# Steady-state expert-weight loads divided between the Sync and Activation DMA queues

A Trainium2 kernel in raw Bass, reviewed for correctness before it was run.

## The reference

~~~python
import jax, jax.numpy as jnp
from jax import lax
import numpy as np
D_MODEL = 2048
BATCH = 1
SEQ = 256
DEPTH = 1
GRID_W = 64
CTX_LEN = 256
HEAD_DIM = 128
NA_HEADS = 8
RET_HEADS = 8
NA_WIDTH = NA_HEADS * HEAD_DIM
RET_WIDTH = RET_HEADS * HEAD_DIM
MIX_WIDTH = NA_WIDTH + RET_WIDTH
WIN_ROWS = 8
WIN_COLS = 16
RET_CHUNK = 128
ROPE_BASE = 10000.0
N_EXPERTS = 16
EXPERT_FF = 1024
CAPACITY_FACTOR = 2
N_MOD = 6
EPS = 1e-6
NEG_INF = -1e30
KV_COLS = 2 * NA_WIDTH + 2 * RET_WIDTH
IN_COLS = KV_COLS + NA_WIDTH + 2 * RET_WIDTH
LAT_SPLITS = (NA_WIDTH, 2 * NA_WIDTH, 2 * NA_WIDTH + RET_WIDTH, KV_COLS, KV_COLS + NA_WIDTH, KV_COLS + NA_WIDTH + RET_WIDTH)
CTX_KV_SPLITS = (NA_WIDTH, 2 * NA_WIDTH, 2 * NA_WIDTH + RET_WIDTH)
CTX_Q_SPLITS = (NA_WIDTH, NA_WIDTH + RET_WIDTH)
kernel_name = 'hybrid_natten_retention_ecmoe_dit_block'
def rms_norm(x, w):
    xf = x.astype(jnp.float32)
    y = xf * lax.rsqrt(jnp.mean(xf * xf, axis=-1, keepdims=True) + EPS)
    return (y * w.astype(jnp.float32)).astype(x.dtype)
def modulate(h, shift, scale):
    return h * (1.0 + scale) + shift
def to_heads(x):
    b, l, w = x.shape
    return x.reshape(b, l, w // HEAD_DIM, HEAD_DIM).transpose(0, 2, 1, 3)
def from_heads(x):
    b, h, l, d = x.shape
    return x.transpose(0, 2, 1, 3).reshape(b, l, h * d)
def _rotate_pairs(x, ang):
    cos, sin = jnp.cos(ang), jnp.sin(ang)
    x1, x2 = jnp.split(x, 2, axis=-1)
    return jnp.concatenate([x1 * cos - x2 * sin, x2 * cos + x1 * sin], axis=-1)
def axial_rope(x, row_pos, col_pos):
    axis_dim = HEAD_DIM // 2
    inv_freq = ROPE_BASE ** (-jnp.arange(0, axis_dim, 2, dtype=jnp.float32) / axis_dim)
    ang_r = row_pos.astype(jnp.float32)[:, None] * inv_freq
    ang_c = col_pos.astype(jnp.float32)[:, None] * inv_freq
    xf = x.astype(jnp.float32)
    out = jnp.concatenate([_rotate_pairs(xf[..., :axis_dim], ang_r), _rotate_pairs(xf[..., axis_dim:], ang_c)], axis=-1)
    return out.astype(x.dtype)
def neighbourhood_attention(q, k, v, k_ctx, v_ctx, rpb, rows):
    b, h, l, dh = q.shape
    kh = min(WIN_ROWS, rows)
    kw = WIN_COLS
    scale = dh ** -0.5
    qg = q.reshape(b, h, rows, GRID_W, dh)
    kg = k.reshape(b, h, rows, GRID_W, dh)
    vg = v.reshape(b, h, rows, GRID_W, dh)
    r = jnp.arange(rows)
    row_start = jnp.clip(r - kh // 2, 0, rows - kh)
    key_rows = row_start[:, None] + jnp.arange(kh)[None, :]
    k_blk = kg[:, :, key_rows]
    v_blk = vg[:, :, key_rows]
    cq = jnp.arange(GRID_W)
    col_start = jnp.clip(cq - kw // 2, 0, GRID_W - kw)
    col_ok = (cq[None, :] >= col_start[:, None]) & (cq[None, :] < col_start[:, None] + kw)
    row_off = key_rows - r[:, None] + (WIN_ROWS - 1)
    col_off = jnp.clip(cq[None, :] - cq[:, None], -(kw - 1), kw - 1) + (WIN_COLS - 1)
    bias = rpb[:, row_off[:, None, :, None], col_off[None, :, None, :]]
    s_win = jnp.einsum('bhrcd,bhrikd->bhrcik', qg, k_blk).astype(jnp.float32) * scale + bias[None].astype(jnp.float32)
    s_win = jnp.where(col_ok[:, None, :], s_win, NEG_INF).reshape(b, h, rows, GRID_W, kh * GRID_W)
    s_ctx = jnp.einsum('bhrcd,bhnd->bhrcn', qg, k_ctx).astype(jnp.float32) * scale
    p = jax.nn.softmax(jnp.concatenate([s_win, s_ctx], axis=-1), axis=-1)
    p_win = p[..., :kh * GRID_W].reshape(b, h, rows, GRID_W, kh, GRID_W).astype(v.dtype)
    p_ctx = p[..., kh * GRID_W:].astype(v.dtype)
    out = jnp.einsum('bhrcik,bhrikd->bhrcd', p_win, v_blk) + jnp.einsum('bhrcn,bhnd->bhrcd', p_ctx, v_ctx)
    return out.reshape(b, h, l, dh)
def context_self_attention(q, k, v):
    s = jnp.einsum('bhnd,bhmd->bhnm', q, k).astype(jnp.float32) * HEAD_DIM ** -0.5
    p = jax.nn.softmax(s, axis=-1).astype(v.dtype)
    return jnp.einsum('bhnm,bhmd->bhnd', p, v)
def retention_chunkwise(q, k, v, log_gamma, state0):
    b, h, l, d = q.shape
    n = l // RET_CHUNK
    pos = jnp.arange(RET_CHUNK, dtype=jnp.float32)
    diff = pos[:, None] - pos[None, :]
    intra = jnp.where(diff >= 0, jnp.exp(log_gamma[:, None, None] * jnp.maximum(diff, 0.0)), 0.0)
    q_decay = jnp.exp(log_gamma[:, None] * (pos + 1.0))
    k_decay = jnp.exp(log_gamma[:, None] * (RET_CHUNK - 1.0 - pos))
    chunk_decay = jnp.exp(log_gamma * RET_CHUNK)[None, :, None, None]
    qc = q.astype(jnp.float32).reshape(b, h, n, RET_CHUNK, d)
    kc = k.astype(jnp.float32).reshape(b, h, n, RET_CHUNK, d)
    vc = v.astype(jnp.float32).reshape(b, h, n, RET_CHUNK, d)
    scores = jnp.einsum('bhnid,bhnjd->bhnij', qc, kc) * intra[None, :, None]
    inner = jnp.einsum('bhnij,bhnje->bhnie', scores, vc)
    chunk_kv = jnp.einsum('bhnjd,bhnje->nbhde', kc * k_decay[None, :, None, :, None], vc)
    def step(state, kv_n):
        return state * chunk_decay + kv_n, state
    _, prev_states = lax.scan(step, state0.astype(jnp.float32), chunk_kv)
    cross = jnp.einsum('bhnid,nbhde->bhnie', qc * q_decay[None, :, None, :, None], prev_states)
    return (inner + cross).reshape(b, h, l, d)
def context_state(k, v, log_gamma, reverse):
    l = k.shape[2]
    m = jnp.arange(l, dtype=jnp.float32)
    dist = m if reverse else (l - 1.0 - m)
    w = jnp.exp(log_gamma[:, None] * dist)
    return jnp.einsum('bhmd,bhme->bhde', k.astype(jnp.float32) * w[None, :, :, None], v.astype(jnp.float32))
def bidirectional_retention(q, k, v, lg_f, lg_b, s_f, s_b):
    fwd = retention_chunkwise(q, k, v, lg_f, s_f)
    bwd = jnp.flip(retention_chunkwise(jnp.flip(q, 2), jnp.flip(k, 2), jnp.flip(v, 2), lg_b, s_b), 2)
    return fwd + bwd
def retention_output(o, g, gn_w):
    mu = jnp.mean(o, axis=-1, keepdims=True)
    var = jnp.mean(jnp.square(o - mu), axis=-1, keepdims=True)
    o = from_heads((o - mu) * lax.rsqrt(var + EPS)) * gn_w.astype(jnp.float32)
    return o.astype(g.dtype) * jax.nn.silu(g)
def expert_choice_ffn(h, w_router, w_gate, w_up, w_down):
    b, n, d = h.shape
    cap = CAPACITY_FACTOR * n // N_EXPERTS
    logits = jnp.einsum('bnd,de->ben', h, w_router).astype(jnp.float32)
    affinity = jax.nn.softmax(logits, axis=1)
    gates, idx = lax.top_k(affinity, cap)
    xe = jax.vmap(lambda hb, ib: hb[ib])(h, idx)
    hid = jax.nn.silu(jnp.einsum('becd,edf->becf', xe, w_gate)) * jnp.einsum('becd,edf->becf', xe, w_up)
    ye = jnp.einsum('becf,efd->becd', hid, w_down) * gates[..., None].astype(h.dtype)
    def combine(idx_b, y_b):
        return jnp.zeros((n, d), y_b.dtype).at[idx_b.reshape(-1)].add(y_b.reshape(-1, d))
    return jax.vmap(combine)(idx, ye)
def setup_inputs(seed: int = 0) -> dict:
    key = jax.random.key(seed)
    ks = jax.random.split(key, 24)
    f32 = jnp.float32
    def nrm(k, shape, scale):
        return jax.random.normal(k, shape, f32) * scale
    gamma0 = 1.0 - 2.0 ** (-5.0 - jnp.arange(RET_HEADS, dtype=f32))
    decay_logit = jnp.log(gamma0) - jnp.log1p(-gamma0)
    return {
        'x': nrm(ks[0], (BATCH, SEQ, D_MODEL), 1.0),
        'c': nrm(ks[1], (BATCH, D_MODEL), 1.0),
        'ctx': nrm(ks[2], (BATCH, CTX_LEN, D_MODEL), 1.0),
        'c_ctx': nrm(ks[3], (D_MODEL,), 1.0),
        'w_mod': nrm(ks[4], (DEPTH, D_MODEL, N_MOD * D_MODEL), 0.5 * D_MODEL ** -0.5),
        'b_mod': nrm(ks[5], (DEPTH, N_MOD * D_MODEL), 0.02),
        'norm_mix_w': 1.0 + nrm(ks[6], (DEPTH, D_MODEL), 0.02),
        'norm_ffn_w': 1.0 + nrm(ks[7], (DEPTH, D_MODEL), 0.02),
        'w_in': nrm(ks[8], (DEPTH, D_MODEL, IN_COLS), D_MODEL ** -0.5),
        'na_rpb': nrm(ks[9], (DEPTH, NA_HEADS, 2 * WIN_ROWS - 1, 2 * WIN_COLS - 1), 0.1),
        'ret_decay_fwd': decay_logit[None] + nrm(ks[10], (DEPTH, RET_HEADS), 0.1),
        'ret_decay_bwd': decay_logit[None] + nrm(ks[11], (DEPTH, RET_HEADS), 0.1),
        'ret_gn_w': 1.0 + nrm(ks[12], (DEPTH, RET_WIDTH), 0.02),
        'w_out': nrm(ks[13], (DEPTH, MIX_WIDTH, D_MODEL), MIX_WIDTH ** -0.5),
        'w_router': nrm(ks[14], (DEPTH, D_MODEL, N_EXPERTS), D_MODEL ** -0.5),
        'w_gate': nrm(ks[15], (DEPTH, N_EXPERTS, D_MODEL, EXPERT_FF), D_MODEL ** -0.5),
        'w_up': nrm(ks[16], (DEPTH, N_EXPERTS, D_MODEL, EXPERT_FF), D_MODEL ** -0.5),
        'w_down': nrm(ks[17], (DEPTH, N_EXPERTS, EXPERT_FF, D_MODEL), EXPERT_FF ** -0.5),
        'final_norm_w': 1.0 + nrm(ks[18], (D_MODEL,), 0.02),
    }
def reference(x, c, ctx, c_ctx, w_mod, b_mod, norm_mix_w, norm_ffn_w, w_in, na_rpb, ret_decay_fwd, ret_decay_bwd, ret_gn_w, w_out, w_router, w_gate, w_up, w_down, final_norm_w):
    seq = x.shape[1]
    rows = seq // GRID_W
    t = jnp.arange(seq)
    row_pos, col_pos = t // GRID_W, t % GRID_W
    h_lat, h_ctx = x, ctx
    for layer in range(DEPTH):
        ctx_out = layer < DEPTH - 1
        mod_lat = jnp.split((jax.nn.silu(c) @ w_mod[layer] + b_mod[layer])[:, None, :], N_MOD, axis=-1)
        mod_ctx = jnp.split(jax.nn.silu(c_ctx) @ w_mod[layer] + b_mod[layer], N_MOD, axis=-1)
        lg_f = jax.nn.log_sigmoid(ret_decay_fwd[layer].astype(jnp.float32))
        lg_b = jax.nn.log_sigmoid(ret_decay_bwd[layer].astype(jnp.float32))
        u_lat = modulate(rms_norm(h_lat, norm_mix_w[layer]), mod_lat[0], mod_lat[1])
        u_ctx = modulate(rms_norm(h_ctx, norm_mix_w[layer]), mod_ctx[0], mod_ctx[1])
        k_na, v_na, k_ret, v_ret, q_na, q_ret, g_ret = jnp.split(u_lat @ w_in[layer], LAT_SPLITS, axis=-1)
        ck_na, cv_na, ck_ret, cv_ret = [to_heads(a) for a in jnp.split(u_ctx @ w_in[layer][:, :KV_COLS], CTX_KV_SPLITS, axis=-1)]
        ck_ret = ck_ret * HEAD_DIM ** -0.5
        s_f = context_state(ck_ret, cv_ret, lg_f, reverse=False)
        s_b = context_state(ck_ret, cv_ret, lg_b, reverse=True)
        na = neighbourhood_attention(to_heads(q_na), to_heads(k_na), to_heads(v_na), ck_na, cv_na, na_rpb[layer], rows)
        q_r = axial_rope(to_heads(q_ret), row_pos, col_pos)
        k_r = axial_rope(to_heads(k_ret), row_pos, col_pos) * HEAD_DIM ** -0.5
        ret = bidirectional_retention(q_r, k_r, to_heads(v_ret), lg_f, lg_b, s_f, s_b)
        mix_lat = jnp.concatenate([from_heads(na), retention_output(ret, g_ret, ret_gn_w[layer])], axis=-1) @ w_out[layer]
        if ctx_out:
            cq_na, cq_ret, cg_ret = jnp.split(u_ctx @ w_in[layer][:, KV_COLS:], CTX_Q_SPLITS, axis=-1)
            zero_state = jnp.zeros_like(s_f)
            na_c = context_self_attention(to_heads(cq_na), ck_na, cv_na)
            ret_c = bidirectional_retention(to_heads(cq_ret), ck_ret, cv_ret, lg_f, lg_b, zero_state, zero_state)
            mix_ctx = jnp.concatenate([from_heads(na_c), retention_output(ret_c, cg_ret, ret_gn_w[layer])], axis=-1) @ w_out[layer]
            h_ctx = h_ctx + mod_ctx[2] * mix_ctx
        h_lat = h_lat + mod_lat[2] * mix_lat
        u2_lat = modulate(rms_norm(h_lat, norm_ffn_w[layer]), mod_lat[3], mod_lat[4])
        h_lat = h_lat + mod_lat[5] * expert_choice_ffn(u2_lat, w_router[layer], w_gate[layer], w_up[layer], w_down[layer])
        if ctx_out:
            u2_ctx = modulate(rms_norm(h_ctx, norm_ffn_w[layer]), mod_ctx[3], mod_ctx[4])
            h_ctx = h_ctx + mod_ctx[5] * expert_choice_ffn(u2_ctx, w_router[layer], w_gate[layer], w_up[layer], w_down[layer])
    return rms_norm(h_lat, final_norm_w)
_drawn_inputs = setup_inputs
def setup_inputs(seed=0):
    import zlib
    import numpy as np
    out = dict(_drawn_inputs(seed))
    spreads = {}
    factors = {'b_mod': 3.121,
     'norm_mix_w': 8.0,
     'norm_ffn_w': 8.0,
     'na_rpb': 25.631,
     'ret_gn_w': 8.0,
     'final_norm_w': 8.061}
    for name, (base, spread) in spreads.items():
        noise = np.random.default_rng([zlib.crc32(name.encode()), seed]).standard_normal(out[name].shape)
        drawn = base * np.exp(spread * noise) if base else spread * noise
        out[name] = __import__('jax').numpy.asarray(drawn.astype(out[name].dtype))
    for name, factor in factors.items():
        out[name] = (out[name] * factor).astype(out[name].dtype)
    return out
~~~

## The kernel before

This version passed the check below.

Parts that the change does not touch are left out, as marked.

~~~python
from contextlib import ExitStack
import concourse.bass as bass
import numpy as np
from concourse import mybir
F32 = mybir.dt.float32
F32R = mybir.dt.float32r
BF16 = mybir.dt.bfloat16
ALU = mybir.AluOpType
ACT = mybir.ActivationFunctionType
AX_X = mybir.AxisListType.X
P = 128
D = 2048
KC = D // P
SEQ = 256
GRID_W = 64
HD = 128
NEG = -1e30
EPS = 1e-6
SCALE = HD ** -0.5
E = 16
FF = 1024
CAP = 32
FC = FF // P
COL = {"kn": 0, "vn": 1024, "kr": 2048, "vr": 3072, "qn": 4096, "qr": 5120, "gr": 6144}
BLOCKS = [(kind, g) for fam in (("kn", "qn", "vn"), ("kr", "qr", "vr", "gr")) for g in range(2) for kind in fam]
NB = len(BLOCKS)
NO = D // 512
MOD_BEFORE = 8
PAIRED = 2
MOD_STEPS = [(b, k) for b in (2, 3) for k in range(KC)] + [(4, k) for k in range(4, KC, 2)] + \
# ... lines 31 to 33 left out
MOD_AT = {step: (MOD_BEFORE + n // KC, n % KC) for n, step in enumerate(MOD_STEPS)}
ASIDE = 11
MOD_SUMS = {((b, k + 1) if k + 1 < KC else (b + 1, 0)): i for (b, k), (i, c) in MOD_AT.items() if c == KC - 1 and i != ASIDE}
MOD_SUMS[6, KC - 1] = ASIDE
MOD_FINISH = {((b, k + 1) if k + 1 < KC else (b + 1, 0)): i for (b, k), i in MOD_SUMS.items()}
AHEAD = 2
LAST = AHEAD + 1
CHUNKS = KC
MIX_FROM = 11
EARLY_MIX = KC - MIX_FROM
SPLIT, SPARE, EARLY, EXTRA = 3, 7, 9, 11
NA_BLOCKS = {3: 0, 6: 1}
RET_BLOCKS = {9: 0, 13: 1}
# ... lines 47 to 91 left out
def host_constants():
# ... lines 93 to 106 left out
    slots = np.tile(np.arange(1, CAP + 1), (P, 1))
    stack = np.tile(np.eye(CAP), (4, 1))
# ... lines 109 to 113 left out
    spread = np.concatenate([np.tile(ident[:, 32 * e:32 * e + 32], (1, 4)) for e in range(4)], 1)
# ... lines 115 to 126 left out
def build(nc, x, x_cols, cond, w_mod_a, w_mod_b, b_row, w_in, rpb, w_out,
          w_gate, w_up, w_down, w_down_last, fw, k_decay, k_small, k_late, out):
    es = ExitStack()
    def at(name, kib, shape, dt=F32):
        return nc.alloc_sbuf_tensor_at(name, [P, *shape], dt, offset=16512 + int(kib * 1024))
    ring = at("ring", 0, [8, 2048])
    ring_b = at("ring_b", 80, [2, 2048])
# ... lines 134 to 187 left out
    def more(name, shape, dt=F32):
        n = int(np.prod(shape)) * (2 if dt == BF16 else 4)
        t_ = at(name, pos[0], shape, dt)
        pos[0] += -(-n // 32) * 32 / 1024
        return t_
    pos[0] = -(-int(pos[0] * 1024) // 32) * 32 / 1024
    csT = more("csT", [KC, 32])
    cin = more("cin", [2, KC])
# ... lines 196 to 237 left out
    bank = [es.enter_context(nc.psum_tensor(f"bank{i}", [P, 512], F32)) for i in range(8)]
    def sem(name):
        return es.enter_context(nc.semaphore(name))
# ... lines 241 to 248 left out
    tok_in = [sem(f"tok_in{t}") for t in range(4)]
    ring_full = [sem(f"ring_full{i}") for i in range(12)]
    spare_full = sem("spare_full")
    early_full = sem("early_full")
# ... lines 253 to 283 left out
    down_begun = sem("down_begun")
    moe_used, gathered, xg_dve = sem("moe_used"), sem("gathered"), sem("xg_dve")
    gu_act, gu_dve, summed, silu_ok, hid_ok = sem("gu_act"), sem("gu_dve"), sem("summed"), sem("silu_ok"), sem("hid_ok")
    g_pe, g_ok, y_ok, comb, comb_add = sem("g_pe"), sem("g_ok"), sem("y_ok"), sem("comb"), sem("comb_add")
# ... lines 288 to 308 left out
    def wait_item(eng, item):
        n = item_at[item]
        eng.wait_ge(ring_full[slot[n]], fill[n])
    n_even = [sum((tiles_of(i) + 1) // 2 for i in range(b)) for b in range(NB + 1)]
    def wait_evacuated(eng, b, t):
# ... lines 314 to 333 left out
    ROPED = 2 * sum(1 for i in kq_blocks if BLOCKS[i][0][1] == "r")
    n_rope = {b: 2 * sum(1 for i in kq_blocks if i < b and BLOCKS[i][0][1] == "r") for b in kq_blocks}
    def wait_turned_read(eng, m):
        for b in kq_blocks:
            if n_kq[b] <= m < n_kq[b] + tiles_of(b):
                if BLOCKS[b][0][0] == "k":
                    eng.wait_ge(kq_dve, n_kk[b] + m - n_kq[b] + 1)
                else:
                    eng.wait_ge(kq_act, n_qq[b] + m - n_kq[b] + 1)
    moe_pairs = [2, 3] + sorted(range(2), key=lambda d: max(free_at[2 * d], free_at[2 * d + 1])) + [4, 5]
    RING = len(moe_pairs)
    def slot_buf(s):
# ... lines 346 to 348 left out
    def moe_item(g, ei, i):
        first = isinstance(g, int) and g == ei == 0
        if first and i == EARLY:
            return early[:, :], early_full, 16
        if first and i == SPARE:
            return spare[:, :], spare_full, 16
        n = ring_place(i) if first else i - 4
        d = moe_pairs[n % RING]
        return pair_buf(d), ring_full[2 * d], g * (16 * 8) + (fills[2 * d] + 16 * (2 * ei + n // RING + 1))
    def moe_parts(g, ei, i):
        if isinstance(g, int) and g == ei == 0 and i == SPLIT:
            return [(halves[s].rearrange("p (k c) -> p k c", k=2), half_full[s], 16) for s in range(2)]
        buf, full, count = moe_item(g, ei, i)
        return [(buf.rearrange("p (k c) -> p k c", k=4), full, count)]
    def pair_buf(d):
        both = ring[:, 2 * d:2 * d + 2, :] if d < 4 else (ring_b if d == 4 else ring_c)[:, :, :]
        return both.rearrange("p s c -> p (s c)")
    last_bank = (bank[5], bank[7])
    def is_final(g, ei):
        return isinstance(g, int) and g == ei == 3
    def comb_bank(g, ei, cb, t):
        return (bank[cb] if t else bank[6]) if is_final(g, ei) else bank[6 + t]
    def combine_waits(g, ei):
        return ei < 3 and not (isinstance(g, int) and g == 3 and ei == 2)
    OUT_PIECES = ((1, 0, 512), (1, 512, 1280), (1, 1280, D), (0, 1024, D))
    def mod_acc(i):
        return (tmp[:, 0:2, :] if i == ASIDE else part[:, :, :]).rearrange("p a n -> p (a n)")
    x_v = x[0].rearrange("(t p) d -> t p d", p=P)
    out_v = out[0].rearrange("(t p) d -> t p d", p=P)
    block = es.enter_context(nc.Block())
    @block.sync
    def _(sp):
        for j in range(4):
            sp.dma_start(xnT[:, 4 * j:4 * j + 4, :].rearrange("p k t -> p (k t)"), x_cols[j]).then_inc(tok_in[j], 16)
        for n, (kind, b, q) in enumerate(items):
            if fill[n] > 16:
                k0, b0, q0 = items[max(i for i in range(n) if slot[i] == slot[n])]
                if k0 == "mod" and b0 < MOD_BEFORE:
                    sp.wait_ge(mod_item_used, 4 * b0 + q0 + 1)
                elif k0 == "mod":
                    sp.wait_ge(mod_mac, KC * (b0 - MOD_BEFORE) + 2 * q0 + 2)
                else:
                    sp.wait_ge(lo_split, place(b0, 4 * q0 + 3) + 1)
            if kind == "mod" and b < MOD_BEFORE:
                src = w_mod_a[b, q]
            elif kind == "mod":
                src = w_mod_b[b - MOD_BEFORE, q]
            else:
                src = w_in[b, q] if b < NB else w_out[b - NB, q]
            sp.dma_start(slot_buf(slot[n]), src).then_inc(ring_full[slot[n]], 16)
        def expert_item(e, i, at_):
            d = moe_pairs[at_ % RING]
            src = (w_gate, w_up, w_down)[i // 4][bass.ds(e, 1), i % 4]
            sp.dma_start(pair_buf(d), src.rearrange("a p n -> (a p) n")).then_inc(ring_full[2 * d], 16)
        def last_down_item(j):
            s = 2 * moe_pairs[(4 + j // 2) % RING] + j % 2
            sp.dma_start(slot_buf(s), w_down_last[j]).then_inc(ring_full[s], 16)
        sp.wait_ge(chunk_used, CHUNKS * NB)
        sp.dma_start(early[:, :], w_down[0, EARLY - 8]).then_inc(early_full, 16)
        sp.wait_ge(ret_out, 8)
        sp.wait_ge(ret_gated, 2)
        ring_items = [i for i in range(18) if i not in (SPLIT, SPARE, EARLY, EXTRA)]
        for i in ring_items[:RING]:
            d = moe_pairs[ring_place(i)]
            if i == 2:
                sp.wait_ge(masks, 8)
                sp.dma_start(extra_a[:, :, :].rearrange("p a n -> p (a n)"), w_down[0, EXTRA - 8][:, 0:2048]).then_inc(extra_full, 16)
                sp.wait_ge(roped, ROPED)
                sp.wait_ge(ret_mix_a, 4)
                sp.wait_ge(a_ready, MOD_BEFORE + 1)
                sp.dma_start(extra_b[:, :, :].rearrange("p a n -> p (a n)"), w_down[0, EXTRA - 8][:, 2048:3584]).then_inc(extra_full, 16)
            if d < 2:
                for s in (2 * d, 2 * d + 1):
                    _, b0, q0 = items[max(n for n in range(n_items) if slot[n] == s)]
                    sp.wait_ge(lo_split, place(b0, 4 * q0 + 3) + 1)
            if d == 4:
                sp.wait_ge(chunk_used, CHUNKS * (NB + NO))
                sp.dma_start(extra_c[:, :], w_down[0, EXTRA - 8][:, 3584:4096]).then_inc(extra_full, 16)
                for s in range(2):
                    sp.dma_start(halves[s][:, :], w_gate[0, SPLIT][:, 2048 * s:2048 * s + 2048]).then_inc(half_full[s], 16)
            if d == 5:
                sp.wait_ge(r_pe, 1)
            expert_item(0, i, ring_place(i))
        sp.wait_ge(h_sq, 2 * NO)
        sp.wait_ge(r_pe, 1)
        sp.dma_start(spare[:, :], w_up[0, SPARE - 4]).then_inc(spare_full, 16)
        for n in ring_items[RING:]:
            sp.wait_ge(moe_used, ring_items[ring_place(n) - RING] + 1)
            expert_item(n // 12, n % 12, ring_place(n))
        with sp.Fori(0, E - 2) as e:
            for n in range(18, 30):
                sp.wait_ge(moe_used, e * 12 + (n - RING + 1))
                if n in (20, 24, 28):
                    sp.sem_inc(down_begun, 1)
                expert_item(e + n // 12, n % 12, n - 4)
        for i in range(6, 8):
            sp.wait_ge(moe_used, 12 * (E - 1) + i - RING + 1)
            expert_item(E - 1, i, i - 4)
        for j in range(8):
            if j % 2 == 0:
                sp.wait_ge(moe_used, 12 * (E - 1) + 8 + j // 2 - RING + 1)
            last_down_item(j)
            if j == 1:
                sp.dma_start(mrow[0:P:32, 1, :], fw.rearrange("(q n) -> q n", q=4)).then_inc(fw_in, 16)
        for i, (t, c0, c1) in enumerate(OUT_PIECES):
            sp.wait_ge(f_out, i + 1)
            sp.dma_start(out_v[t][:, c0:c1], h2n[:, t, c0:c1]).then_inc(out_done, 16)
        sp.wait_ge(out_done, 16 * (len(OUT_PIECES) + 1))
    @block.tensor
    def _(pe):
        mm = nc.tensor.matmul
        def mod_item(i, q):
            if i >= 2 and q == 0:
                pe.wait_ge(mod_add, i - 1)
            wait_item(pe, ("mod", i, q))
            w = slot_buf(slot[item_at["mod", i, q]]).rearrange("p (k c) -> p k c", k=4)
            for quad in range(4):
                last = mm(bank[6 + i % 2][32 * quad:32 * quad + 32, :], csT[:, 4 * q + quad, :],
                          w[:, quad, :], start=q == 0, stop=q == 3)
            last.then_inc(mod_item_used, 1)
        def mod_sums(i):
            if i < MOD_BEFORE:
                if i == 0:
                    pe.wait_ge(consts_in, 16)
                pe.wait_ge(part_act, i + 1)
                for j in range(4):
                    last = mm(bank[6 + i % 2][:, 2 * j:2 * j + 2], part[:, i % 2, P * j:P * j + P], sel, start=True, stop=True)
            else:
                pe.wait_ge(mod_mac, KC * (i - MOD_BEFORE + 1))
                pe.wait_ge(mod_add, i)
                acc = mod_acc(i)
                for half in range(2):
                    if (i - 4) // 2 in (2, 5):
                        quad = 2 * (i % 2) + half
                        last = mm(bank[7][32 * quad:32 * quad + 1, :], ones[:, 0:1], acc[:, 512 * half:512 * half + 512], start=True, stop=True)
                    else:
                        for i2 in range(4 * half, 4 * half + 4):
                            last = mm(bank[7][:, 2 * i2:2 * i2 + 2], acc[:, ffn_dims(i2)], ones[:, 0:2], start=True, stop=True)
            last.then_inc(mod_small, 1)
        def project(b, k, tiles=None):
            cidx = place(b, k)
            if b == 0:
                pe.wait_ge(ul_ok, k + 1)
            if b == NB and k < EARLY_MIX:
                pe.wait_ge(ml_ok, k + 1)
            elif b == NB:
                pe.wait_ge(ml_late, k - EARLY_MIX + 1)
            pe.wait_ge(lo_split, cidx + 1)
            wh, wl = whl[:, cidx % (AHEAD + 1), 0, :], whl[:, cidx % (AHEAD + 1), 1, :]
            hi, lo = (uh, ul) if b < NB else (mh, ml)
            for t in range(tiles_of(b)) if tiles is None else tiles:
                if k == 0 and before[b, t]:
                    wait_evacuated(pe, *before[b, t])
                ps = bank[bank_of(b, t)][:, :]
                cols = slice(P * t, P * t + P)
                if is_direct(b):
                    n = SEQ if BLOCKS[b][0] == "qn" else 2 * SEQ
                    to = ps[:, query_cols(b, t)] if BLOCKS[b][0] == "qn" else ps
                    shared = b == 1
                    mm(to, wh[:, cols], hi[:, k, 0:n], start=k == 0 and not (shared and t >= 2), stop=False)
                    mm(to, wl[:, cols], hi[:, k, 0:n], start=False, stop=False)
                    last = mm(to, wh[:, cols], lo[:, k, 0:n], start=False, stop=k == KC - 1 and not (shared and t < 2))
                else:
                    mm(ps, hi[:, k, cols], wh, start=k == 0, stop=False)
                    mm(ps, hi[:, k, cols], wl, start=False, stop=False)
                    last = mm(ps, lo[:, k, cols], wh, start=False, stop=k == KC - 1)
                if t == tiles_of(b) - 1:
# ... lines 516 to 734 left out
        def gather(g, j):
            for k in range(2 * j, 2 * j + 2):
                for t in range(2):
                    last = mm(bank[2 + j % 2][:, P * (k % 2):P * (k % 2) + P], h[:, t, ffn_dims(k)],
                              ohr[:, t, bass.ds(g * P, P)], start=t == 0, stop=t == 1)
            last.then_inc(gathered, 1)
        def combine(g, ei, cb):
# ... lines 742 to 744 left out
            for t in range(2):
                if not is_final(g, ei):
                    pe.wait_ge(comb_add, g * 32 + max(8 * ei + 2 * cb + t, 1))
                mm(comb_bank(g, ei, cb, t)[:, :], gcur[:, P * t:P * t + P], yy[:, cb, :],
# ... lines 749 to 752 left out
        def down_rows(g, ei):
            for j in range(4):
                if isinstance(g, int) and g == ei == 0 and 8 + j == EXTRA:
                    pe.wait_ge(extra_full, 48)
                    pieces = extra
# ... lines 758 to 761 left out
                for r in (2 * j, 2 * j + 1):
                    for cb in range(4):
                        quad = (r + cb) % 4
                        last = mm(bank[cb][32 * quad:32 * quad + 32, :], hT[:, r, :], pieces[4 * (r % 2) + cb],
                                  start=r < 4, stop=r >= 4)
                last.then_inc(moe_used, 1)
            if not combine_waits(g, ei):
                for cb in range(4):
                    combine(g, ei, cb)
        def down_columns(g, ei):
            for j in range(8):
                cb, r = j // 2, j % 2
                s = 2 * moe_pairs[(4 + j // 2) % RING] + j % 2
                pe.wait_ge(ring_full[s], 16 * 8 * g + fills[s] + 16 * (2 * ei + (4 + j // 2) // RING + 1) if j % 2 == 0 else fills[s] + 16)
                w = slot_buf(s).rearrange("p (k c) -> p k c", k=4)
                for kk in range(4):
                    last = mm(bank[cb][32 * kk:32 * kk + 32, :], hT[:, 4 * r + kk, :], w[:, kk, :],
                              start=r == 0, stop=r == 1)
                last.then_inc(moe_used, 1)
                if j in (2, 4):
                    combine(g, ei, cb - 1)
# ... lines 783 to 794 left out
        def expert(g, ei, down):
            first = isinstance(g, int) and g == ei == 0
            final = isinstance(g, int) and g == ei == 3
            if final:
                pe.wait_ge(comb_add, g * 32 + (8 * ei + 1))
            elif ei:
                if isinstance(g, int) and g == 0 and ei == 1:
                    keep_clock(10, 7)
                pe.wait_ge(y_ok, g * 16 + (4 * ei + 1))
            for m in range(2):
                for j in range(4):
# ... lines 806 to 818 left out
                    for half in range(2):
                        for kk in range(4):
                            last = mm(bank[2 * m + half][32 * kk:32 * kk + 32, :],
                                      xg[:, 4 * j + kk, CAP * ei:CAP * ei + CAP],
                                      parts[kk // of][0][:, kk % of, 512 * half:512 * half + 512],
                                      start=j == 0, stop=j == 3)
                    last.then_inc(moe_used, 1)
                    if ei and m == 0 and combine_waits(g, ei - 1):
                        combine(g, ei - 1, j)
# ... lines 828 to 842 left out
            if ei == 0:
# ... lines 844 to 851 left out
                pe.wait_ge(tg_ok, g + 1)
            if not final:
                spread_gates(g, ei)
            pe.wait_ge(gu_act, g * 8 + (2 * ei + 2))
# ... lines 856 to 864 left out
        for ei in range(4):
            expert(0, ei, down_rows)
        with pe.Fori(1, 3) as g:
            pe.wait_ge(y_ok, g * 16 + 1)
            for ei in range(4):
# ... lines 870 to 874 left out
    def _(act):
# ... lines 876 to 909 left out
        def evacuate(b):
            kind = BLOCKS[b][0][0]
            for t in range(0, tiles_of(b), 2):
                wait_projected(act, b, t)
                if is_direct(b):
# ... lines 915 to 918 left out
                    else:
                        a(qT[:, t, :], bank[bank_of(b, t)][:, query_cols(b, t)], ACT.Copy, scale=SCALE).then_inc(ev_act, 1)
                    continue
                if kind in "kq":
                    dst = tmp[:, stage_of(b, t), :]
# ... lines 924 to 938 left out
        def query_tile(b, t):
            act.wait_ge(kq_turned, n_kq[b] + t + 1)
            src = bank[6 + (n_kq[b] + t) % 2][:, :].rearrange("p (h n) -> p h n", h=4)
            a(qT[:, :, P * t:P * t + P], src, ACT.Copy, scale=SCALE).then_inc(kq_act, 1)
        def na_exponent(g, u):
            n = 8 * g + u
# ... lines 945 to 947 left out
        def na_keep(g, u):
            act.wait_ge(na_turned, 8 * g + u + 1)
            src = bank[6][:, :].rearrange("p (k n) -> p k n", k=4)
            a(pT[:, (u // 2) % 2, :, P * (u % 2):P * (u % 2) + P], src, ACT.Copy).then_inc(na_pt, 1)
        def na_mixed(g, u):
            hn = 4 * g + u // 2
# ... lines 954 to 964 left out
        def ret_keep(g, hh):
            n = 4 * g + hh
            act.wait_ge(ret_out, n + 1)
            if hh == 0 and g:
                act.wait_ge(ret_turned, 1)
            src = bank[6 + hh % 2][:, 0:SEQ].rearrange("p (t e) -> p t e", t=2)
            a(pb[:, :, P * hh:P * hh + P], src, ACT.Copy).then_inc(ret_kept, 1)
        def ret_mixed(g, half):
            act.wait_ge(ret_turned, g + 1)
# ... lines 974 to 1022 left out
            prev = b - 1
            for k in range(KC):
                if k == 0 and 0 <= prev < NB:
                    evacuate(prev)
                    if prev in RET_BLOCKS:
                        ret_keep(RET_BLOCKS[prev], 3)
                if prev in RET_BLOCKS and k == 9:
                    ret_mixed(RET_BLOCKS[prev], 0)
                    ret_mixed(RET_BLOCKS[prev], 1)
                if b == NB - 1 and k >= MIX_FROM:
                    mix_upper(k - MIX_FROM)
                if CHUNKS * b + k + AHEAD < CHUNKS * (NB + NO):
                    ahead(CHUNKS * b + k + AHEAD)
                if b == 2 and k == 6:
                    decay_logs()
                if b == 2 and k == 1:
                    act.dma_start(bias[:, :, :, :].rearrange("p h s c -> p (h s c)"),
                                  rpb.rearrange("p h s c -> p (h s c)")).then_inc(bias_in, 16)
                if b == 3 and k == 1:
                    act.dma_start(decay[:, :], k_decay).then_inc(decay_in, 16)
                if prev in kq_blocks and BLOCKS[prev][0][0] == "q" and 4 <= k < 6:
                    query_tile(prev, k - 4)
                if b in NA_BLOCKS:
                    g = NA_BLOCKS[b]
                    if 4 <= k < 12:
                        na_exponent(g, k - 4)
                    if 6 <= k < 14:
                        na_keep(g, k - 6)
                    if 7 <= k < 15 and k % 2 == 0:
                        na_mixed(g, k - 7)
                if b + 1 in RET_BLOCKS and k == 12:
                    gamma_powers(4 * RET_BLOCKS[b + 1])
                if b in RET_BLOCKS:
                    g = RET_BLOCKS[b]
                    if k in (2, 5, 8):
                        gamma_powers(4 * g + 1 + (k - 2) // 3)
                    if k in (6, 9, 12):
                        ret_keep(g, (k - 6) // 3)
                if prev in RET_BLOCKS and k == 2:
                    act.wait_ge(ev_dve, n_even[prev] + 1)
                    act.wait_ge(ev_act, n_even[prev] + 1)
                    a(gg[:, :, :], gg[:, :, :], ACT.Silu).then_inc(gate_act, 1)
                if b == NB and k == 2:
                    act.wait_ge(chunk_used, CHUNKS * NB)
                    for t in range(2):
                        act.dma_start(h[:, t, :], x_v[t]).then_inc(h_in, 16)
                if b == NB + 1 and k == 5:
                    act.wait_ge(ret_turned, 2)
                    act.dma_start(spread[:, :, :], k_late[:, 0:512].rearrange("p (e m) -> p e m", e=4)).then_inc(late_in, 16)
                    act.dma_start(tri[:, :], k_late[:, 512:640]).then_inc(late_in, 16)
                if b > NB and k == 5:
                    keep_stream(b - NB - 1)
                if b > NB and k in (3, 4):
                    cb, t = b - 1 - NB, k - 3
                    act.wait_ge(h_ready, 2 * cb + t + 1)
                    a(tmp[:, t, :], h[:, t, 512 * cb:512 * cb + 512], ACT.Square,
                      accum_out=ss[:, 4 * t + cb:4 * t + cb + 1]).then_inc(h_sq, 1)
        for t in range(2):
            act.wait_ge(h_ready, 2 * NO - 1 + t)
            a(tmp[:, t, :], h[:, t, 1536:2048], ACT.Square, accum_out=ss[:, 4 * t + 3:4 * t + 4]).then_inc(h_sq, 1)
        keep_stream(NO - 1)
        a(psumm[:, 0:1], mhalf[:, 0:1], ACT.Exp)
        act.wait_ge(r_dve, 1)
        a(aff[:, :, :], aff[:, :, :], ACT.Exp).then_inc(r_act, 1)
        def keep_half(g, ei, m):
            act.wait_ge(moe_used, g * 48 + (12 * ei + 4 * m + 4))
            if m == 0:
                act.wait_ge(summed, g * 4 + (ei + 1))
            a(gup[:, 2 * m, :], bank[2 * m][:, :], ACT.Copy).then_inc(gu_act, 1)
        def gate_silu(g, ei):
            act.wait_ge(hid_ok, g * 4 + (ei + 1))
            a(sgate[:, :, :], bank[4][:, 0:SEQ].rearrange("p (f n) -> p f n", f=FC), ACT.Silu).then_inc(silu_ok, 1)
        def group(g):
            act.wait_ge(og_pe, g + 1)
            a(tg[:, :], bank[5][:, SEQ:2 * SEQ], ACT.Copy).then_inc(tg_ok, 1)
            for ei in range(4):
                keep_half(g, ei, 0)
                if isinstance(g, int) and g == ei == 3:
                    act.wait_ge(gate_sum, 1)
                    gate_silu(g, ei)
                    keep_half(g, ei, 1)
                else:
                    keep_half(g, ei, 1)
                    act.wait_ge(summed, g * 4 + (ei + 2))
                    gate_silu(g, ei)
        with act.Fori(0, 3) as g:
            group(g)
        group(3)
        for i in range(8):
            cb, t = i // 2, i % 2
            if cb == 3:
                act.wait_ge(comb, E * 8 - 8 + i + 2)
                src = last_bank[t][:, :]
            else:
                act.wait_ge(comb_add, E * 8 - 8 + i + 2)
                src = h[:, t, 512 * cb:512 * cb + 512]
            a(tmp[:, t, :], src, ACT.Square, accum_out=ss[:, 4 * t + cb:4 * t + cb + 1]).then_inc(f_sq_a, 1)
            if i >= 1:
                act.wait_ge(f_sq_a, i)
        act.wait_ge(f_pre, 6)
        act.wait_ge(f_rstd, 1)
        a(h2n[:, 0, 0:1024], h2n[:, 0, 0:1024], ACT.Copy, scale=rs[:, 0:1]).then_inc(f_out_a, 1)
        act.wait_ge(f_out_a, 1)
        act.dma_start(out_v[0][:, 0:1024], h2n[:, 0, 0:1024]).then_inc(out_done, 16)
    @block.vector
    def _(dve):
        v = nc.vector
        links = [0]
        def link(ins):
            links[0] += 1
            ins.then_inc(dve_link, 1)
            dve.wait_ge(dve_link, links[0])
        for j in range(4):
            dve.wait_ge(squares, j + 1)
            link(v.tensor_tensor(sq[:, j, 0:1024], sq[:, j, 0:1024], sq[:, j, 1024:2048], ALU.add))
            v.tensor_tensor(stat[:, j, :], sq[:, j, 0:512], sq[:, j, 512:1024], ALU.add).then_inc(folded, 1)
        dve.wait_ge(token_sq, 4)
        v.tensor_scalar(rs[:, 4:8], bank[5][:, 0:4], 1.0 / D, EPS, ALU.mult, ALU.add).then_inc(mean_sq, 1)
        dve.wait_ge(consts_in, 16)
        dve.wait_ge(rstd_ok, 1)
        for t in range(4):
            last = v.tensor_scalar(diag[:, P * t:P * t + P], ident, rs[:, t:t + 1], None, ALU.mult)
        last.then_inc(diag_ok, 1)
        dve.wait_ge(rstd_pe, 1)
        v.tensor_copy(rstd_b, bank[4][:, :]).then_inc(rstd_kept, 1)
        dve.wait_ge(rstd_kept, 1)
        def normalize(k):
            v.tensor_tensor(xnT[:, k, :], xnT[:, k, :], rstd_b, ALU.mult).then_inc(normed, 1)
        def decay_logs(last):
            if last:
                dve.wait_ge(lg_act, 1)
                link(v.tensor_scalar(lg[:, 0, :], decs, 0.0, None, ALU.min))
                v.tensor_tensor(lg[:, 3, :], lg[:, 0, :], lg[:, 2, :], ALU.subtract).then_inc(lg_dve, 1)
            else:
                link(v.tensor_scalar(lg[:, 3, :], decs, -1.0, None, ALU.mult))
                v.tensor_tensor(lg[:, 0, :], lg[:, 3, :], decs, ALU.max).then_inc(lg_dve, 1)
        def mod_finish(i):
            dve.wait_ge(mod_small, i + 1)
            m = (i - 4) // 2
            if i < MOD_BEFORE:
                for mi in range(2):
                    last = v.tensor_tensor(modc[:, mi, 2 * i:2 * i + 2, :],
                                           bank[6 + i % 2][:, 4 * mi:4 * mi + 4].rearrange("p (k c) -> p k c", c=2),
                                           bcol[:, mi, 2 * i:2 * i + 2].unsqueeze(2).broadcast_to([P, 2, 2]), ALU.add)
                last.then_inc(mod_add, 1)
            elif m in (2, 5):
                if i == MOD_BEFORE:
                    dve.wait_ge(rows_in, 32)
                for half in range(2):
                    r = 32 * (2 * (i % 2) + half)
                    last = v.tensor_tensor(mrow[r:r + 1, m // 3, :], mrow[r:r + 1, m // 3, :], bank[7][r:r + 1, :], ALU.add)
                last.then_inc(mod_add, 1)
            else:
                mi = m - 1
                k0 = 8 * (i % 2)
                v.tensor_tensor(modc[:, mi, k0:k0 + 8, :], bank[7][:, 0:16].rearrange("p (k c) -> p k c", c=2),
                                bcol[:, mi, k0:k0 + 8].unsqueeze(2).broadcast_to([P, 8, 2]), ALU.add).then_inc(mod_add, 1)
        def mod_multiply(i, k):
            if k == 0:
                dve.wait_ge(mod_small, i - 1 if i in (ASIDE, ASIDE + 1) else i)
            if k % 2 == 0:
# ... lines 1184 to 1207 left out
        def evacuate(b):
            kind = BLOCKS[b][0][0]
            for t in range(1, tiles_of(b), 2):
                wait_projected(dve, b, t)
                if is_direct(b):
# ... lines 1213 to 1216 left out
                    else:
                        v.tensor_scalar(qT[:, t, :], bank[bank_of(b, t)][:, query_cols(b, t)], SCALE, None, ALU.mult).then_inc(ev_dve, 1)
                    continue
                if kind in "kq":
                    dst = tmp[:, stage_of(b, t), :]
# ... lines 1222 to 1234 left out
        def key_tile(b, i):
            t = turn_order(b)[i]
            dve.wait_ge(kq_turned, n_kq[b] + i + 1)
            src = bank[6 + (n_kq[b] + i) % 2][:, :].rearrange("p (h n) -> p h n", h=4)
            v.tensor_copy(kT[:, :, P * t:P * t + P], src).then_inc(kq_dve, 1)
        def na_bias(g, u):
            n = 8 * g + u
# ... lines 1242 to 1307 left out
        def keep_stream(cb):
            dve.wait_ge(h_turned, cb + 1)
            if cb == 0:
                dve.wait_ge(ml_late, MIX_FROM)
            src = bank[1 if cb == NO - 1 else 7][:, :].rearrange("p (k n) -> p k n", k=2)
            v.tensor_copy(hTT[:, 4 * cb + 2:4 * cb + 4, :], src).then_inc(ht_dve, 1)
        def residual(cb):
            b = NB + cb
# ... lines 1316 to 1474 left out
        def down_rows(g, ei):
            dve.wait_ge(m5_kept, 4)
            dve.wait_ge(moe_used, g * 48 + (12 * ei + 12))
            for cb in range(4):
                weighted(cb)
            into_acc = not isinstance(g, int)
            if into_acc:
                dve.wait_ge(acc_zero, 1)
            for cb in range(4):
                scattered(g, ei, cb, into_acc)
        def down_columns(g, ei):
            for cb in range(4):
                dve.wait_ge(moe_used, g * 48 + (12 * ei + 2 * cb + 10))
                weighted(cb)
                if cb < 2:
                    scattered(g, ei, cb)
            scattered(g, ei, 2)
        def tokens_of(g):
# ... lines 1493 to 1498 left out
            for t in range(2):
                last = v.tensor_tensor(oha[:, t, :].rearrange("p (e s) -> p e s", e=4),
                                       oh[t][:, bass.ds(g * P, P)].rearrange("p (e s) -> p e s", e=4),
                                       aff[:, t, bass.ds(g * 4, 4)].unsqueeze(2).broadcast_to([P, 4, CAP]), ALU.mult)
            last.then_inc(og_ok, 1)
        def expert(g, ei, down):
            def keep_half(m):
                dve.wait_ge(moe_used, g * 48 + (12 * ei + 4 * m + 4))
                if m == 0:
                    dve.wait_ge(summed, g * 4 + (ei + 1))
                v.tensor_copy(gup[:, 2 * m + 1, :], bank[2 * m + 1][:, :]).then_inc(gu_dve, 1)
            final = isinstance(g, int) and g == ei == 3
            keep_half(0)
            if not final:
                keep_half(1)
            dve.wait_ge(g_pe, g * 4 + (ei + 1))
# ... lines 1515 to 1522 left out
            down(g, ei)
        with dve.Fori(0, 3) as g:
            tokens_of(g)
            for ei in range(4):
# ... lines 1527 to 1547 left out
    def _(pool):
# ... lines 1549 to 1624 left out
        pool.wait_ge(rstd_ok, 2)
        pool.wait_ge(moe_used, SPLIT + 1)
        for cb in range(4):
            row_on_all(m5[:, 512 * cb:512 * cb + 512], 1, cb).then_inc(m5_kept, 1)
            pool.wait_ge(m5_kept, cb + 1)
        pool.wait_ge(moe_used, EARLY + 1)
        gp.memset(acc[:, :, :], 0.0).then_inc(acc_zero, 1)
        pool.wait_ge(fw_in, 16)
        pool.wait_ge(acc_zero, 1)
        pool.wait_ge(moe_used, EXTRA + 1)
        for cb in range(4):
            row_on_all(fwb[:, 512 * cb:512 * cb + 512], 1, cb).then_inc(fw_kept, 1)
# ... lines 1637 to 1647 left out
def kernel(**inputs):
    import concourse.bacc as bacc
    from concourse.bass_utils import run_bass_kernel_spmd
    def cols(a):
# ... lines 1652 to 1665 left out
    small = [consts["small"], cols(b_mod[0]), cols(b_mod[1]), cols(b_mod[3]), cols(b_mod[4]),
             cols(inputs["norm_mix_w"]), cols(inputs["norm_ffn_w"]), cols(inputs["ret_gn_w"]),
             mine(inputs["ret_decay_fwd"], 8), mine(inputs["ret_decay_bwd"], 8), consts["turn"], router]
    last_down = np.asarray(inputs["w_down"])[0, E - 1]
    tokens = np.concatenate([np.asarray(inputs["x"])[0], np.asarray(inputs["ctx"])[0]], 0)
    arrays = {
# ... lines 1672 to 1681 left out
        "w_out": tiles(np.stack([w_out[512 * q:512 * q + 512, 512 * j:512 * j + 512] for j in range(NO) for q in range(4)]), (NO, 4)),
        "w_gate": wide_items(inputs["w_gate"]), "w_up": wide_items(inputs["w_up"]), "w_down": wide_items(inputs["w_down"]),
        "w_down_last": tiles(np.stack([last_down[512 * r:512 * r + 512, 512 * j:512 * j + 512]
                                       for j in range(4) for r in range(2)]), (8,)), "fw": inputs["final_norm_w"],
# ... lines 1686 to 1689 left out
    for name, a in arrays.items():
        a = np.ascontiguousarray(a)
        feeds[f"in_{name}"] = a
        args.append(nc.dram_tensor(f"in_{name}", a.shape, mybir.dt.from_np(a.dtype), kind="ExternalInput").ap())
    args.append(nc.dram_tensor("out_0", (1, SEQ, D), F32, kind="ExternalOutput").ap())
# ... lines 1695 to 1698 left out
~~~

## The change

The loads that refill the six-pair expert-weight ring were all issued by the Sync engine, one wait and one DMA at a time. The change keeps the even-numbered items on Sync and issues the odd-numbered ones from the Activation engine through a helper, `next_item`, placed among that engine's copies and SiLU work. Each moved load keeps its source block, its ring pair, its full-semaphore and its `moe_used` threshold. Group 0 is taken out of the Activation loop so that the first expert, which has its own load code, can be skipped at build time.

~~~diff
--- before.py
+++ after.py
@@ -436,8 +436,10 @@
             sp.wait_ge(moe_used, ring_items[ring_place(n) - RING] + 1)
             expert_item(n // 12, n % 12, ring_place(n))
         with sp.Fori(0, E - 2) as e:
             for n in range(18, 30):
+                if n % 2:
+                    continue
                 sp.wait_ge(moe_used, e * 12 + (n - RING + 1))
                 if n in (20, 24, 28):
                     sp.sem_inc(down_begun, 1)
                 expert_item(e + n // 12, n % 12, n - 4)
@@ -1094,19 +1096,34 @@
             a(sgate[:, :, :], bank[4][:, 0:SEQ].rearrange("p (f n) -> p f n", f=FC), ACT.Silu).then_inc(silu_ok, 1)
         def group(g):
             act.wait_ge(og_pe, g + 1)
             a(tg[:, :], bank[5][:, SEQ:2 * SEQ], ACT.Copy).then_inc(tg_ok, 1)
+            def next_item(ei, n):
+                x = g * 4 + ei
+                if isinstance(g, int) and not 1 <= x <= E - 2:
+                    return
+                act.wait_ge(moe_used, g * 48 + (12 * ei + n - 17))
+                src = (w_gate, w_up, w_down)[n % 12 // 4][bass.ds(g * 4 + (ei - 1 + n // 12), 1), n % 4]
+                d = moe_pairs[(n - 4) % RING]
+                act.dma_start(pair_buf(d), src.rearrange("a p n -> (a p) n")).then_inc(ring_full[2 * d], 16)
             for ei in range(4):
+                next_item(ei, 19)
                 keep_half(g, ei, 0)
+                next_item(ei, 21)
+                next_item(ei, 23)
                 if isinstance(g, int) and g == ei == 3:
                     act.wait_ge(gate_sum, 1)
                     gate_silu(g, ei)
                     keep_half(g, ei, 1)
                 else:
                     keep_half(g, ei, 1)
+                    next_item(ei, 25)
                     act.wait_ge(summed, g * 4 + (ei + 2))
                     gate_silu(g, ei)
-        with act.Fori(0, 3) as g:
+                next_item(ei, 27)
+                next_item(ei, 29)
+        group(0)
+        with act.Fori(1, 3) as g:
             group(g)
         group(3)
         for i in range(8):
             cb, t = i // 2, i % 2
~~~

## The check

The check is the build for the chip, then a run in the instruction-level simulator with its race detector on. The run must end, and the outputs must be finite and agree with the reference within bounds. The ways it can end:

A. it passes
B. a data race: two accesses to the same memory (SBUF, PSUM or DRAM) that nothing orders, a PSUM bank conflict among them
C. a semaphore race: a wait that different increments can meet, or an increment or clear that is not ordered with a wait and can change what the wait sees
D. deadlock or hang: instructions wait on each other for ever, whether the build finds the cycle, the simulator stops, or the run times out
E. NaN or inf turns up in an output or on the way
F. wrong values: finite, but they differ from the reference by more than the check allows
G. a read of memory that was never written or still holds another tile's data, or an access out of bounds
H. the build refuses the kernel: no space, an operand or instruction that the hardware rules do not allow, or a check of the builder such as low-precision accumulation
I. the chip stops the program with an error

## The review, before the run

**Index and count equivalence (safe).** Write x = 4g + ei and e = x − 1.
- The Sync wait was `e * 12 + (n - RING + 1)` with RING = 6, so 12e + n − 5. The new wait, `g * 48 + (12 * ei + n - 17)`, is 12x + n − 17, the same number.
- The expert index `g * 4 + (ei - 1 + n // 12)` equals e + n // 12.
- The pair `moe_pairs[(n - 4) % RING]` is unchanged.
- Sync's 14 trips are e = 0..13. The new code covers x = 1..3 in `group(0)`, 4..11 in the loop and 12..14 in `group(3)`. Nothing is lost or doubled.

**Ring semaphores and buffers (safe).** RING is even, so even n always fall on ring places 0, 2, 4 and odd n on 1, 3, 5. In steady state each `ring_full[2 * d]` has one issuing queue. At the hand-overs from and to Sync, the new issuer waits on `moe_used`. The tensor engine raises that only after waiting for the previous fill and reading it. Fills of one pair are therefore ordered, and no wait can be met by a foreign increment.

**`down_begun` (safe).** Its increments sit at n = 20, 24 and 28, all even, so Sync still performs them at the same thresholds.

**Shapes, dtypes, numerics (safe).** The DMA has the same form as `expert_item`. The Activation queue already issues plain loads, and results do not depend on the issuer.

**Order inside the Activation stream (doubtful).** An in-order engine now carries loads that the tensor engine needs, behind waits that the tensor engine must satisfy. For one expert:
- n = 19 waits for 12x+2 and loads item 7 of expert x, the last up block.
- n = 21 and 23 wait for 12x+4 and 12x+6 and load down items 9 and 11. Only gate and up matmuls are needed to get there.
- n = 25 waits for 12x+8 and loads item 1 of expert x+1.
- n = 27 and 29 come after `gate_silu`, which the down matmuls need. They wait for 12x+10 and 12x+12. The down pass needs nothing later from Activation, so these are met.

For ei = 1..3 the chain closes without a cycle.

For ei = 0 the stream begins with `act.wait_ge(og_pe, g + 1)` and the `tg` copy. Only then does it reach `next_item(0, 19)`. On the tensor engine, `if ei == 0:` stands after the `m`/`j` loop over items 0..7 and ends in `pe.wait_ge(tg_ok, g + 1)`. The hidden lines of that block are where the transpose of `oha` into `bank[5][:, SEQ:2*SEQ]`, and its `og_pe` increment, naturally belong. If so, `og_pe` rises only after item 7 has been multiplied.

At g = 0 this is harmless, because x = 0 is skipped and Sync loads those items before its loop. At g = 1, x = 4:
1. Activation has loaded items 1, 3 and 5 of expert 4 at the end of group 0, and waits for `og_pe` ≥ 2.
2. Sync loads item 6 at `moe_used` ≥ 49.
3. The tensor engine consumes items 0..6, so `moe_used` reaches 48 + 7 = 55. It then waits on the full-semaphore for item 7.
4. Item 7 is the n = 19 load, whose threshold of 50 is already met, but its instruction stands behind the `og_pe` wait.

The tensor engine waits for Activation's DMA while Activation waits for a tensor instruction after it. Sync and Vector then run dry. Before the change, Sync issued item 7 without regard to `og_pe`, so the late increment only delayed `keep_half`.

The escape is an `og_pe` increment in the hidden part of the `m`/`j` loop, before item 7. The `tg_ok` wait inside the post-loop block makes that unlikely.

**Least trusted place:** `act.wait_ge(og_pe, g + 1)` ahead of `next_item(ei, 19)` at ei = 0, first exercised at g = 1.

Chances: A 0.13, B 0.02, C 0.03, D 0.78, E 0.005, F 0.01, G 0.01, H 0.01, I 0.005.

Forecast: D.

## The result

The version deadlocked.

~~~text
DeadlockException: Deadlock detected!
simulate(): machine quiescent with 39 timeline(s) still parked — deadlock:
  core 0 I-10515: parked on SemWait { wait: SyncWait { sync_type: semaphore, id: 105, ant_name: Some("fw_in"), wait_mode: sem_ge_imm, wait_value: Some(16), wait_reg: None }, receive_overhead_ns: 8 }
  core 0 I-10559: parked on SemWait { wait: SyncWait { sync_type: semaphore, id: 211, ant_name: Some("moe_used"), wait_mode: sem_ge_reg, wait_value: None, wait_reg: Some("SP_tmp_542") }, receive_overhead_ns: 0 }
  core 0 I-10564: parked on DeviceAcquire { device: Engine { engine: PE, component: WAIT_STAGE }, role: OTHER, parts: DeviceParts { mask: 65535, mode: 0 } }
  core 0 I-10567: parked on DeviceAcquire { device: Engine { engine: Activation, component: WAIT_STAGE }, role: OTHER, parts: DeviceParts { mask: 65535, mode: 0 } }
  core 0 I-10582: parked on DeviceAcquire { device: Engine { engine: DVE, component: WAIT_STAGE }, role: OTHER, parts: DeviceParts { mask: 65535, mode: 0 } }
  core 0 I-5363: parked on DeviceAcquire { device: Engine { engine: PE, component: WAIT_STAGE }, role: OTHER, parts: DeviceParts { mask: 65535, mode: 0 } }
  core 0 I-5363: parked on SemWait { wait: SyncWait { sync_type: semaphore, id: 115, ant_name: Some("ring_full2"), wait_mode: sem_ge_reg, wait_value: None, wait_reg: Some("PE_tmp_5360") }, receive_overhead_ns: 29 }
  core 0 I-5364: parked on DeviceAcquire { device: Engine { engine: PE, component: WAIT_STAGE }, role: OTHER, parts: DeviceParts { mask: 65535, mode: 0 } }
  core 0 I-5365: parked on DeviceAcquire { device: Engine { engine: PE, component: WAIT_STAGE }, role: OTHER, parts: DeviceParts { mask: 65535, mode: 0 } }
  core 0 I-5366: parked on DeviceAcquire { device: Engine { engine: PE, component: WAIT_STAGE }, role: OTHER, parts: DeviceParts { mask: 65535, mode: 0 } }
  core 0 I-5367: parked on DeviceAcquire { device: Engine { engine: PE, component: WAIT_STAGE }, role: OTHER, parts: DeviceParts { mask: 65535, mode: 0 } }
  core 0 I-5368: parked on DeviceAcquire { device: Engine { engine: PE, component: WAIT_STAGE }, role: OTHER, parts: DeviceParts { mask: 65535, mode: 0 } }
  core 0 I-5369: parked on DeviceAcquire { device: Engine { engine: PE, component: WAIT_STAGE }, role: OTHER, parts: DeviceParts { mask: 65535, mode: 0 } }
  core 0 I-7896: parked on SemWait { wait: SyncWait { sync_type: semaphore, id: 208, ant_name: Some("og_pe"), wait_mode: sem_ge_reg, wait_value: None, wait_reg: Some("Activation_tmp_7893") }, receive_overhead_ns: 8 }
[cut]
~~~

## The repair

A later version passed the same check. Against the failing version:

~~~diff
--- before.py
+++ after.py
@@ -1089,33 +1089,34 @@
         def keep_half(g, ei, m):
             act.wait_ge(moe_used, g * 48 + (12 * ei + 4 * m + 4))
             if m == 0:
                 act.wait_ge(summed, g * 4 + (ei + 1))
             a(gup[:, 2 * m, :], bank[2 * m][:, :], ACT.Copy).then_inc(gu_act, 1)
         def gate_silu(g, ei):
             act.wait_ge(hid_ok, g * 4 + (ei + 1))
             a(sgate[:, :, :], bank[4][:, 0:SEQ].rearrange("p (f n) -> p f n", f=FC), ACT.Silu).then_inc(silu_ok, 1)
         def group(g):
-            act.wait_ge(og_pe, g + 1)
-            a(tg[:, :], bank[5][:, SEQ:2 * SEQ], ACT.Copy).then_inc(tg_ok, 1)
             def next_item(ei, n):
                 x = g * 4 + ei
                 if isinstance(g, int) and not 1 <= x <= E - 2:
                     return
                 act.wait_ge(moe_used, g * 48 + (12 * ei + n - 17))
                 src = (w_gate, w_up, w_down)[n % 12 // 4][bass.ds(g * 4 + (ei - 1 + n // 12), 1), n % 4]
                 d = moe_pairs[(n - 4) % RING]
                 act.dma_start(pair_buf(d), src.rearrange("a p n -> (a p) n")).then_inc(ring_full[2 * d], 16)
             for ei in range(4):
                 next_item(ei, 19)
                 keep_half(g, ei, 0)
                 next_item(ei, 21)
                 next_item(ei, 23)
+                if ei == 0:
+                    act.wait_ge(og_pe, g + 1)
+                    a(tg[:, :], bank[5][:, SEQ:2 * SEQ], ACT.Copy).then_inc(tg_ok, 1)
                 if isinstance(g, int) and g == ei == 3:
                     act.wait_ge(gate_sum, 1)
                     gate_silu(g, ei)
                     keep_half(g, ei, 1)
                 else:
                     keep_half(g, ei, 1)
                     next_item(ei, 25)
                     act.wait_ge(summed, g * 4 + (ei + 2))
                     gate_silu(g, ei)
~~~

## Which parts matter

Each of these was run through the same check:

- only the part of the repair at lines 1098 to 1099 (from `act.wait_ge(og_pe, g + 1)`) of the failing version: deadlocked, as before
- only the part of the repair at lines 1113 to 1113 (from `if isinstance(g, int) and g == ei == 3:`) of the failing version: failed with a data race ("RaceCondition: Single-core race (core 0) / WRITE(tg_89) without proper synchronization with prior op WRITE(tg_89) which is Activation instruction #476, but this WRITE is only synchronized with Activation instructions through #475. / Prior Instruction I-7819 : ACT Activation wait:S[og_pe]>=1 out=[dt.float32@tg_89_set:[[256, 128], [1, 256]]] in=[dt.float32@bank5_set+256:[[512, 128], [1, 256]], 0, 1, 0] func=ActivationFunctionType.Copy  update:S[tg_ok]++1")

## Why

The fault is the order of two things in Activation's in-order stream. `group(g)` opens with `act.wait_ge(og_pe, g + 1)` and the copy to `tg`. Only after that, at `ei = 0`, comes `next_item(ei, 19)`. From group 1 on, that call is now the sole issuer of item 7, the last up block of the group's first expert.

Place both sides in code order.

- Activation: the `og_pe` wait, the `tg` copy (which raises `tg_ok`), then the load of item 7.
- Tensor engine: in `expert(g, 0, ...)` the `m`/`j` loop over items 0 to 7, then the `if ei == 0:` block that ends in `pe.wait_ge(tg_ok, g + 1)`. The increment of `og_pe` is in a part left out. The result fits only if it comes after the full-semaphore wait that parked the tensor engine.

So the tensor engine waits for a DMA that stands behind Activation's `og_pe` wait, and Activation waits for an increment that stands behind the tensor engine's wait.

Group 0 escapes. `next_item` returns for x = 0, and Sync loads that expert's items before its loop.

At g = 1, x = 4, by count:
- Activation loaded items 1, 3 and 5 of expert 4 at the end of group 0 (n = 25, 27, 29 with x = 3). It then waits for `og_pe` ≥ 2.
- Sync supplies item 6 (n = 18) once `moe_used` reaches 49.
- The tensor engine uses items 0 to 6 and brings `moe_used` to 55. Item 7 is missing.
- Item 7's own threshold is 48 + 2 = 50, already met. Its instruction is simply not reached.
- Sync passes n = 20, 22 and 24 (51, 53, 55) and stops at n = 26, which needs 57.

The report agrees. Activation is parked on `og_pe` with a register value, so inside the loop. The tensor engine is parked on `ring_full2` and Sync on `moe_used`. Item 7 lies on ring place 15 % 6 = 3, so `ring_full2` is its semaphore if `moe_pairs[3]` is 1. The `fw_in` wait is a bystander, because Sync issues that load after its loop.

The repair is one move. It deletes the two `og_pe`/`tg` lines at the head of `group` and inserts them under `if ei == 0:` after `next_item(ei, 23)`. Ahead of the wait now stand items 19, 21 and 23, with thresholds 12x+2, 12x+4 and 12x+6, and `keep_half(g, 0, 0)`. Items 0 to 6 alone meet every `moe_used` threshold among these. `keep_half(g, 0, 0)` also waits on `summed`, whose increments are in a part left out. The cycle through item 7 is therefore cut and not hidden, and the full repair passed. It has no unrelated lines.

The runs of parts show that both halves are needed, but neither tests the cycle alone.
- Deletion alone deadlocked. By the code it removes the only shown raiser of `tg_ok`, which would stop the tensor engine already in group 0. No message for that run is shown.
- Insertion alone does the copy twice, and the second write of `tg` races with the first. The prior instruction waits for `og_pe` ≥ 1 as a constant, which is group 0. That run failed on group 0's copies, so it says nothing about the deadlock at g = 1.

Not settled: the exact line of the `og_pe` increment, the value of `moe_pairs[3]`, and the trip number, which the report does not print. Placing the wait directly after `next_item(ei, 19)` should also break the cycle (not run).

## On a chip

The same cycle should hang a chip: in program order both queues hold an instruction whose release lies behind the other's wait, and no timing gets round that. This rests on the code's order and on the Trainium skill's "Debugging Trainium Hangs", which lists an unsatisfiable set of semaphore waits as a cause of hangs and a timeout as the outcome. No chip run is shown.

## The review in hindsight

The review forecast D and named the place. The deciding step was to stop treating the moved loads as a list of matching thresholds and to read them as positions in Activation's stream: "Item 7 is the n = 19 load, whose threshold of 50 is already met, but its instruction stands behind the `og_pe` wait."

Separating `ei = 0` from `ei = 1..3`, and group 0 from group 1, found the first trip where the order matters. The count of `moe_used` reaching 55 gave the stopping point.

The increment of `og_pe` was in a part left out. The review inferred its place from the `tg_ok` wait in the block after the loop, said so, and named what would refute it. The parked waits on `og_pe` and `ring_full2` fit that inference. No step in the review is contradicted by the result.

## What to carry to other kernels

When a load moves from a dedicated issuing queue to a compute engine's queue, equal thresholds, addresses and counts are not enough. List every wait that now stands before the load in the new stream, and ask whether its increment can come before the consumer needs that load. For each place where a moved load stands in the stream, check the first trip on which it really runs there, because skipped trips at the start can hide the cycle. When a wait and its copy are moved to cure such a cycle, deletion and insertion belong together: here each half alone failed.
